# A change to a kernel

A Trainium2 kernel in raw Bass. Each change is traced through the code before it is run; then its result is given, and at the end why.

## The inputs

From the reference program:

~~~python
D_MODEL = 1024
BATCH = 1
SEQ = 256
DEPTH = 2
MIX_WIDTH = D_MODEL
SSD_HEADS = 8
SSD_HEAD_DIM = 64
SSD_INNER = SSD_HEADS * SSD_HEAD_DIM
SSD_GROUPS = 2
SSD_STATE = 128
SSD_CONV = 4
SSD_CHUNK = 256
SSD_XBC = SSD_INNER + 2 * SSD_GROUPS * SSD_STATE
SC_HEADS = 4
SC_HEAD_DIM = 64
SC_WIDTH = SC_HEADS * SC_HEAD_DIM
SC_CONV = 3
NSA_HEADS = 4
NSA_HEAD_DIM = 64
NSA_WIDTH = NSA_HEADS * NSA_HEAD_DIM
NSA_KV = NSA_HEAD_DIM
CMP_BLOCK = 32
CMP_STRIDE = 16
CMP_HIDDEN = 128
SEL_BLOCK = 64
SEL_TOPK = 16
SEL_LOCAL = 2
WINDOW = 512
Q_BLOCK = 128
ROPE_THETA = 10000.0
D_FF = 2752
FFN_CONV = 3
EPS = 1e-6
NEG = -1e30
FORCE = 1e9
IN_SIZES = (SSD_INNER, SSD_XBC, SSD_HEADS, SC_WIDTH, SC_WIDTH, SC_WIDTH, NSA_WIDTH,
            NSA_KV, NSA_KV, NSA_KV, NSA_KV, NSA_KV, NSA_KV, 3 * NSA_HEADS)
N_IN = sum(IN_SIZES)
GRID_W = 64
CTX_LEN = 256
N_MIXERS = 4
N_MOD = 9
D_FF_2 = 2816
ROPE_BASE = 10000.0
ROPE_DIM = 64
NEG_INF = -1e30
MLA_HEADS = 8
MLA_Q_RANK = 512
MLA_NOPE = 128
def setup_inputs(seed=0):
    out = dict(first_inputs(seed))
    for name, value in second_inputs(seed + 1).items():
        if name != "x":
            out[name + "_2"] = value
    return out
def setup_inputs(seed=0):
    import zlib
    import numpy as np
    out = dict(_drawn_inputs(seed))
    spreads = {}
    factors = {'ssd_d': 5.875,
     'ssd_norm_w': 3.509,
     'cmp_k_pos': 8.0,
     'cmp_v_pos': 8.0,
     'ffn_norm_w': 3.17,
     'ffn_conv_b': 3.16,
     'final_norm_w': 2.776,
     'mod_b_2': 2.872,
     'norm_g_2': 8.0,
     'final_norm_g_2': 2.802,
     'mla_q_norm_2': 8.0,
     'mla_kv_norm_2': 8.0,
     'swa_sink_2': 8.0}
    for name, (base, spread) in spreads.items():
        noise = np.random.default_rng([zlib.crc32(name.encode()), seed]).standard_normal(out[name].shape)
        drawn = base * np.exp(spread * noise) if base else spread * noise
        out[name] = jnp.asarray(drawn.astype(out[name].dtype))
    for name, factor in factors.items():
        out[name] = (out[name] * factor).astype(out[name].dtype)
    return out
~~~

## The kernel

This version passes the check below. Parts that the changes do not touch are left out, as marked.

~~~python
from contextlib import ExitStack
import concourse.bass as bass
import numpy as np
from concourse import mybir
F32 = mybir.dt.float32
F32R = mybir.dt.float32r
ALU = mybir.AluOpType
ACT = mybir.ActivationFunctionType
AXX = mybir.AxisListType.X
P = 128
DM = 1024
KD = DM // P
T = 256
# ... lines 14 to 32 left out
HALF_FF = 11
DOWN = HALF_FF * P
# ... lines 35 to 37 left out
MOD_FIRST, MOD_COUNT = {"mod": 0}, {"mod": MOD_PANELS}
# ... lines 39 to 43 left out
def ffn_stages(name):
    return [(name + "_up0", HALF_FF, PANEL), (name + "_down0", KD, DOWN),
            (name + "_up1", HALF_FF, PANEL), (name + "_down1", KD, DOWN)]
STAGES += ffn_stages("m0a") + [("mla_down", 4, PANEL), ("mla_o", 4, PANEL)] + ffn_stages("m0b") + ffn_stages("m1a")
STAGES += [("swa_qkv", 7, PANEL), ("swa_o", 4, PANEL), ("m1b_up", FF2_TILES, PANEL), ("m1b_down", 2 * KD, DOWN)]
# ... lines 49 to 64 left out
for _name, _steps in ([("l0_down", [*range(0, 14, 2), 13, 15]), ("l1_in", IN_ORDER[6:9:2]), ("l1_out", range(1, 2)),
                       ("l1_down", range(0, 8, 2))]
                      + [("m0a_up0", range(HALF_FF)), ("m0a_down0", range(4)), ("m0a_up1", range(HALF_FF)),
                         ("m0b_up0", range(HALF_FF)), ("m0b_up1", range(HALF_FF)),
                         ("m1a_up0", range(HALF_FF)), ("m1a_up1", range(7))]):
# ... lines 70 to 79 left out
STREAM = ([(name, count, width, True) for name, count, width in STAGES] + [("mod", MOD_PANELS, KD * MODW, False)]
# ... lines 81 to 83 left out
for (_name, _n), _k in SPLIT_AT.items():
    ORDER.append((_name, _n, WIDTH[_name]))
    ORDER += [(n, j, PANEL) for n, j in WHOLE_AFTER.get((_name, _n), ())]
    ORDER += [("mod", g, DM) for g in _mods.get(_k, ())]
# ... lines 88 to 95 left out
    out, at = {}, 0
# ... lines 97 to 112 left out
        self.at = {}
    def take(self, name, n):
        base = self.at.get(name, 0)
        self.at[name] = base + n
        return base
class Chain:
    def __init__(self, eng, sem):
        self.eng, self.sem, self.n = eng, sem, 0
    def __call__(self, ins):
        self.n += 1
        ins.then_inc(self.sem, 1)
        self.eng.wait_ge(self.sem, self.n)
def raw_slot(name, n):
    return RAW_AT[name, n] % RAW
def landed_value(name, n):
    return RAW_AT[name, n] // RAW * 16 + 16
def half_used(name, n):
    return name.endswith("_in") and n == 1, (name.endswith("_in") and n == 2) or (name == "swa_qkv" and n in (4, 5))
def landed_part(name, n, x):
    first, blocks = half_used(name, n)
    if blocks:
        return x[:, 0:PANEL].rearrange("p (t k c) -> p t k c", t=2, k=KD)[:, :, :, 0:64]
    return x[:, 0:KD * P if first else WIDTH[name]]
def split_part(name, n, x):
    first, blocks = half_used(name, n)
# ... lines 138 to 143 stand in the diff
    ctx = ExitStack()
    with ctx:
        bytes_at = [nc.sbuf_base + 31 & ~31]
        def sb(name, shape, dt=F32, at=None):
            off = bytes_at[0] if at is None else at
            size = 4 * int(np.prod(shape[1:])) + 31 & ~31
            if at is None:
                bytes_at[0] += size
            assert off + size <= nc.sbuf_usable_end, name
            return nc.alloc_sbuf_tensor_at("sb_" + name, shape, dt, offset=off)
        sems = {}
        def S(name):
            if name not in sems:
                sems[name] = ctx.enter_context(nc.semaphore(name))
            return sems[name]
        raw = [sb(f"raw{s}", [P, PANEL]) for s in range(RAW)]
        w_hi = [sb(f"w_hi{s}", [P, PANEL], F32R) for s in range(HALVES)]
        w_lo = [sb(f"w_lo{s}", [P, PANEL], F32R) for s in range(HALVES)]
        res = sb("res", [P, KD, 2 * T])
        H = bytes_at[0]
        bytes_at[0] += 32768
        h_wide = [sb(f"h_{n}", [P, KD, 2 * T], F32R, at=H + 16384 * i) for i, n in enumerate(("hi", "lo"))]
        h_thin = [sb(f"hx_{n}", [P, KD, T], F32R, at=H + 8192 * i) for i, n in enumerate(("hi", "lo"))]
        raw_in = [sb(f"raw_{n}", [P, KD - 1, RAW_W], F32R, at=H + 16384 + 7232 * i) for i, n in enumerate(("hi", "lo"))]
        ropet = sb("ropet", [P, 2, 2 * T], at=H + 16384)
        cbT = sb("cbT", [P, GROUPS, 384], at=H + 20480)
        tpos = sb("tpos", [P, CMP_BLOCK * N_CMP + 20], at=H + 23552)
        tpos_of = tpos[:, 0:CMP_BLOCK * N_CMP].rearrange("p (c i n) -> p c i n", c=2, i=CMP_BLOCK // 2)
        kvr = sb("kvr", [P, T], at=H + 25600)
        kvv = sb("kvv", [P, T], at=H + 28672)
        sct = sb("sct", [P, 2, T], at=H + 26624)
        M = bytes_at[0]
# ... lines 176 to 181 stand in the diff
        params = sb("params", [P, PARAM_W])
        consts = sb("consts", [P, CONST_W])
        modT = sb("modT", [P, LAYERS * N_MOD * KD, 2])
        cond = sb("cond", [P, 2, DM])
        sq = sb("sq", [P, 2, 2 * T])
        sq_sum = sb("sq_sum", [P, 2 * T])
        eps = sb("eps", [P, 1])
        eps_squared = sb("eps_squared", [P, 1])
        first_gain = sb("first_gain", [P, KD])
        root_warm = sb("root_warm", [P, 1])
        gate_shift = sb("gate_shift", [P, 2])
        rstd = sb("rstd", [P, 2 * T])
        inv = {n: sb(f"inv{n}", [P, P]) for n in (1024, 512, 256)}
        A = bytes_at[0]
        bytes_at[0] += 12288
        sbS = sb("sbS", [P, 2, 512], at=A)
        sbP = sb("sbP", [P, 2, 512], at=A + 4096)
        sbPT = sb("sbPT", [P, 2, 512], at=A + 8192)
        nP = sb("nP", [P, 2, 2, 512], at=A)
        nPT = sb("nPT", [P, 2, 512], at=A + 8192)
        decays = [sb(f"decays{i}", [P, 2, 384], at=H + at) for i, at in enumerate((16384, 29696))]
        latP = sb("latP", [P, 2, 2, 512], at=A)
# ... lines 204 to 226 left out
        bank = [ctx.enter_context(nc.psum_tensor(f"bank{b}", [P, 512], F32)) for b in range(8)]
# ... lines 228 to 238 left out
        U, at = region(0, U_TILES, UW)
        xc, at = region(at, 8, T)
        xdt, at = region(at, 2, INNER)
        yss = U[:, 0:4, PAD:UW]
        nsa_y = U[:, 4:6, PAD:UW]
        krq, at = region(at, 4, T)
        tm, at = region(at, 2, TM)
        acsT, at = region(at, T)
        nPCT, at = region(at, 2, P)
        lat_hi = sb("lat_hi", [P, 6, 512], F32R, at=M)
        lat_lo = [sb(f"lat_lo{i}", [P, 3, 512], F32R, at=H + 16384 * i + 10240) for i in range(2)]
        key_rope, at = region(6 * 512, 512)
# ... lines 251 to 259 left out
        swP = sb("swP", [P, 2, 2, 512], at=M)
        swPT = sb("swPT", [P, 2, 2, 512], at=M + 8192)
        sq_q, at = region(KD * 2 * T, 8, T)
        sq_qrot, at = region(at, 8, T)
        sq_k, at = region(at, SWA_KV, 512)
        sq_v, at = region(at, 4, T)
# ... lines 266 to 271 left out
        def lat_unit(u):
            p, b = u // 4, u % 4
            return p, b, slice(b * P, (b + 1) * P), 512 if b < 2 else T
# ... lines 275 to 282 left out
        def mod(l, c, k, s):
            q = (l * N_MOD + c) * KD + k
            return modT[:, q, s:s + 1]
# ... lines 286 to 293 left out
        halves = (slice(0, 64), slice(64, P))
        def nsa_unit(u):
            i, b = u // 2, u % 2
            return i, b, slice(b * P, (b + 1) * P), (b + 1) * P
        def swa_unit(u):
            return u // 2, u % 2, slice(u % 2 * P, (u % 2 + 1) * P), halves
# ... lines 300 to 303 left out
        def _(sp):
            for half in range(2):
                sp.dma_start(res[:, 4 * half:4 * half + 4, 0:T], xT[:, 4 * half:4 * half + 4, :]).then_inc(S(f"x_in{half}"), 16)
            sp.sem_inc(S("raw_free"), RAW)
            for k, (name, n, width) in enumerate(ORDER):
# ... lines 309 to 312 left out
                if (name, n) == ("l0_out", 0):
                    sp.dma_start(res[:, :, T:2 * T], ctxT).then_inc(S("ctx_in"), 16)
# ... lines 315 to 317 left out
                if name == "mod":
# ... lines 319 to 326 left out
            for n in inv:
                nc.gpsimd.memset(inv[n][:, :], 1.0 / n).then_inc(S("fills"), 1)
            nc.gpsimd.memset(eps[:, :], EPS).then_inc(S("fills"), 1)
            nc.gpsimd.memset(eps_squared[:, :], EPS * EPS).then_inc(S("fills"), 1)
            squares_at, added = 0, 0
            for squares, adds, a, b in NORMS:
                for k in range(1, adds + 1):
                    pool.wait_ge(S("norm_sq"), squares_at + k + 1)
                    if added:
                        pool.wait_ge(S("sq_added"), added)
                    nc.gpsimd.tensor_tensor(sq_sum[:, a:b], sq[:, k % 2, a:b], sq_sum[:, a:b],
                                            ALU.add).then_inc(S("sq_added"), 1)
                    added += 1
                squares_at += squares
        @block.tensor
        def _(pe):
            tally = Tally()
            take = tally.take
            def mm(out, lhsT, rhs, start, stop):
                return nc.tensor.matmul(out, lhsT, rhs, start=start, stop=stop, skip_group_check=True)
            def mm3(out, w, x, start, stop):
                (wh, wl), (xh, xl) = w, x
# ... lines 349 to 354 stand in the diff
                return w_hi[slot], w_lo[slot]
            def whole(name, n):
                slot = raw_slot(name, n)
                pe.wait_ge(S(f"landed{slot}"), landed_value(name, n))
                return raw[slot]
            def both(pair, *index):
                return tuple(x[index] for x in pair)
            def cols(w, a, n=P):
                return both(w, slice(None), slice(a, a + n))
            def norm(K, N, const, at=0, o=7):
                b = take("norm_sq", K)
                a = take("sq_added", max(K - 2, 0))
                c = take("rms_done", 1)
                if c:
                    pe.wait_ge(S("rms_done"), c)
                pe.wait_ge(S("norm_sq"), b + K - 1)
                if K > 2:
                    pe.wait_ge(S("sq_added"), a + K - 2)
                mm(bank[o][:, at:at + N], inv[const][:, :], sq_sum[:, at:at + N], True, False)
                pe.wait_ge(S("norm_sq"), b + K)
                mm(bank[o][:, at:at + N], inv[const][:, :], sq[:, (K - 1) % 2, at:at + N], False,
                   True).then_inc(S("norm_sum"), 1)
            def norm_by_stream():
# ... lines 378 to 380 left out
                def one(s):
                    at = slice(s * T, (s + 1) * T)
# ... lines 383 to 400 left out
            def split_input(N, K=KD):
                per = N // T
                b = take("norm_split", K * per)
                def ready(k=K - 1):
                    pe.wait_ge(S("norm_split"), b + (k + 1) * per)
# ... lines 406 to 411 left out
            def first_panels(name, order, ready, sums):
                ws = {}
                for s in order:
                    at = slice(s * T, (s + 1) * T)
                    for n in range(2):
                        if s == order[0]:
                            ws[n] = panel(name, FIRST.get(name, (0, 1))[n])
                        for k in range(KD):
                            if n == 0:
                                ready(s, k)
                            for half in range(2):
                                last = mm3(bank[2 * n + half][:, at], cols(ws[n], (half * KD + k) * P),
                                           both(h_wide, slice(None), k, at), k == 0, k == KD - 1)
# ... lines 425 to 428 left out
            def project_by_stream(name, ready):
# ... lines 430 to 432 left out
                for n in range(KD // 2):
                    w = panel(name, n)
                    for s, at in ((0, slice(0, T)), (1, slice(T, 2 * T))) if n == KD // 2 - 1 else ((0, slice(0, 2 * T)),):
                        for t in range(2):
# ... lines 437 to 442 left out
                            for k in range(KD):
                                if m == s == 0:
                                    ready(k)
                                last = mm3(o[:, at], cols(w, (t * KD + k) * P), both(h, slice(None), k, at),
# ... lines 447 to 454 left out
            def down_by_stream(name, mid_base):
                b = take("res_done", KD + 2)
                sums = norm_by_stream()
                f = [hidden(x, 2 * T) for x in (f_hi, f_lo)]
                def tile(m, w, k, at, s=0):
                    return mm3(part_bank(m, s)[:, at], cols(w, k * P), both(f, slice(None), k, at), k == 0, k == HALF_FF - 1)
                ws = []
                for m in range(KD):
# ... lines 463 to 465 left out
                    for k in range(HALF_FF):
                        if m == 0 and k in (0, HALF_FF - 1):
                            pe.wait_ge(S("ff_mid"), mid_base + HALF_FF - (0 if k else 1))
                        last = tile(m, ws[m], k, slice(0, 2 * T if m < KD - 2 else T))
                    last.then_inc(S("panels_used" if m < KD - 2 else "part_done"), 1)
                for m in (KD - 2, KD - 1):
                    if m == KD - 1:
                        pe.wait_ge(S("res_done"), b + KD - 1)
                    for k in range(HALF_FF):
                        last = tile(m, ws[m], k, slice(T, 2 * T), 1)
                        if m == KD - 2 and k == 5:
                            sums(0)
                    last.then_inc(S("panels_used"), 1)
                return sums
            def project(name, N, ready):
                b = take("res_done", KD)
                h = h_of(N)
                for n in range(KD // 2):
                    w = panel(name, n)
                    for t in range(2):
                        m = 2 * n + t
                        if m >= 2:
                            pe.wait_ge(S("res_done"), b + m - 1)
                        for k in range(KD):
                            if m == 0:
                                ready(k)
                            last = mm3(bank[4 + t][:, 0:N], cols(w, (t * KD + k) * P), both(h, slice(None), k),
                                       k == 0, k == KD - 1)
                        last.then_inc(S("panels_used" if t else "half_panel"), 1)
            def down(name, N, mid_base):
                b = take("res_done", KD)
                f = [hidden(x, N) for x in (f_hi, f_lo)]
                per = 2 * T // N
                for n in range(KD * per):
                    w = panel(name, n)
                    m, part = n // per, n % per
                    if part == 0 and m >= 2:
                        pe.wait_ge(S("res_done"), b + m - 1)
# ... lines 504 to 512 stand in the diff
                h = h_of(N)
                for n in range(first, count):
                    w = panel(name, n)
                    if n >= 2:
                        pe.wait_ge(S(sem), b + n - 1)
                    for half in range(2):
                        o = bank[2 * (n % 2) + half][:, 0:N]
                        for k in range(KD):
                            if ready and n == half == 0:
                                ready(k)
                            last = mm3(o, cols(w, (half * KD + k) * P), both(h, slice(None), k), k == 0, k == KD - 1)
                    last.then_inc(S("panels_used"), 1)
                return b
            def ffn1_raw(l):
                name = f"l{l}_up"
                ready = split_input(T)
                b = take("up_evac", FF1_TILES)
                def step(n, w, half, k, start):
                    return mm3(bank[1 - n % 2][:, half * T:(half + 1) * T], cols(w, (half * KD + k) * P),
                               [x[:, 0:T] for x in raw_of(k)], start, k == KD - 1)
                for n in range(FF1_TILES):
                    w = panel(name, n)
# ... lines 535 to 548 left out
            def ffn2_raw(name):
                ready = split_input(T)
                b = take("ff_mid", FF2_TILES)
                def step(n, w, half, k):
                    return mm3(bank[2 * (n % 2) + half][:, 0:RAW_W], cols(w, (half * KD + k) * P),
# ... lines 554 to 573 left out
            def ffn2_wide(name, sums, order=(0, 1)):
                first_panels(name + "_up0", order, stream_input(order), sums)
                b = up(name + "_up0", HALF_FF, 2 * T, "ff_mid", first=2)
                down(name + "_down0", 2 * T, b)
                b = up(name + "_up1", HALF_FF, 2 * T, "ff_mid")
                return down_by_stream(name + "_down1", b)
            def mixers(l):
# ... lines 581 to 585 left out
                for k in range(KD):
                    ready(k)
                    for tb in range(2):
                        last = mm3(bank[2 + tb][:, 0:T], both(h, slice(None), k, slice(tb * P, (tb + 1) * P)),
                                   cols(w, k * TM, T), k == 0, k == KD - 1)
                last.then_inc(S("panels_used"), 1)
                held = {}
                def in_steps(a, b):
                    for i in range(a, b):
# ... lines 595 to 601 left out
                        last = mm3(in_bank(j)[:, t * T:(t + 1) * T], cols(held[0], (t * KD + k) * P),
                                   both(h, slice(None), k), k == 0, k == KD - 1)
# ... lines 604 to 680 left out
                def head_pair(t):
# ... lines 682 to 685 left out
                    for kb, to, at in ((0, slice(0, T), slice(0, T)), (1, slice(P, T), slice(T, 384))):
# ... lines 687 to 733 left out
                def out_part(n, ks):
                    for t in range(2):
                        for k in ks:
                            if n == t == 0:
                                pe.wait_ge(S("mixed"), m + (1, 2, 3, 4, 5, 6, 7, 8)[(4, 5, 6, 0, 1, 2, 3, 7).index(k)])
                            last = mm3(out_bank(2 * n + t)[:, 0:T], cols(ws[n], (t * KD + k) * P), both(h, slice(None), k),
# ... lines 740 to 805 left out
            for i, n in ((2, 1), (3, 3)):
                w = panel("mla_down", n)
                pe.wait_ge(S("lat_evac"), i - 1)
                for t in range(2 if n < 3 else 1):
                    for k in range(KD):
                        last = mm3(bank[2 * (i % 2) + t][:, :], cols(w, (t * KD + k) * P), both(h, slice(None), k),
# ... lines 812 to 817 left out
            for b4 in range(4):
                blk = slice(b4 * P, (b4 + 1) * P)
# ... lines 820 to 829 left out
            def pair_tile(p, t, w, K, at0, src):
                tile_free(p, t)
                o = pair_bank(p, t)[:, :]
                for k in range(K):
                    wh, wl = cols(w, at0 + k * P)
                    mm(o, wh, lat_hi[:, src + k, :], k == 0, False)
                    mm(o, wl, lat_hi[:, src + k, :], False, False)
                for k in range(K):
                    if p == 0 and t in (0, 4):
                        pe.wait_ge(S("q_low" if t else "kv_low"), k + 1)
                    last = mm(o, cols(w, at0 + k * P)[0], latent_low(src + k), False, k == K - 1)
                return last
            def pair_keys(p):
# ... lines 843 to 849 left out
                for t in range(2, 4):
                    tile_free(p, t)
                    for tb in range(2):
                        b4 = 2 * (t - 2) + tb
                        o, blk = pair_bank(p, t)[:, tb * T:(tb + 1) * T], slice(b4 * P, (b4 + 1) * P)
                        for k in range(2):
                            wh, wl = cols(w, 512 + k * T, T)
                            mm(o, lat_hi[:, 4 + k, blk], wh, k == 0, False)
                            mm(o, lat_hi[:, 4 + k, blk], wl, False, False)
                            last = mm(o, latent_low(4 + k)[:, blk], wh, False, k == 1)
# ... lines 860 to 947 left out
            for n in range(7):
# ... lines 949 to 951 left out
                if n == 0:
                    for k in range(KD):
                        ready(0, k)
                        for t in range(2):
                            last = mm3(bank[0][:, t * T:(t + 1) * T], cols(w, (t * KD + k) * P),
                                       both(h, slice(None), k, slice(0, T)), k == t == 0, k == KD - 1)
                        if k == 2:
                            sums(1)
                for t in range(2) if n else ():
                    if n < 4:
                        for k in range(KD):
                            last = mm3(bank[n % 2][:, t * T:(t + 1) * T], cols(w, (t * KD + k) * P),
                                       both(h, slice(None), k, slice(0, T)), k == 0, k == KD - 1)
                    elif n < 6:
                        if t:
                            continue
                        for k in range(KD):
                            if n == 4:
                                ready(1, k)
                            last = mm3(bank[2 * (n % 2)][:, :], cols(w, k * P), both(h, slice(None), k),
                                       k == 0, k == KD - 1)
                    else:
                        for tb in range(2):
# ... lines 975 to 978 left out
                            for k in range(KD):
                                last = mm3(bank[4 + t][:, tb * T:(tb + 1) * T],
                                           both(h, slice(None), k, slice(c * P, (c + 1) * P)), cols(w, k * T, T),
# ... lines 982 to 1023 left out
        def _(act):
# ... lines 1025 to 1066 left out
            def res_square(N):
                b = take("res_done", KD)
                one = square(KD, lambda k: res[:, k, 0:N], N)
# ... lines 1070 to 1073 left out
            def square_by_stream():
# ... lines 1075 to 1078 left out
                def wide(k):
# ... lines 1080 to 1083 left out
                    run(out[:, :], res[:, k, :], ACT.Square).then_inc(S("norm_sq"), 1)
                def part(k, s):
                    act.wait_ge(S("res_done"), b + KD - 1 + 2 * s + k - (KD - 2))
                    act.wait_ge(S("sq_added"), a + k - 2)
                    run(sq[:, k % 2, s * T:(s + 1) * T], res[:, k, s * T:(s + 1) * T], ACT.Square).then_inc(S("norm_sq"), 1)
# ... lines 1089 to 1092 left out
                return wide, part, root
            def enter(after, tools, shift, first=True, x_done=None, c_half=None):
                _, part, root = tools
                b = take("norm_scaled", 2 * KD)
                def tile(n):
                    s, k = divmod(n, KD)
                    at = slice(s * T, (s + 1) * T)
                    act.wait_ge(S("norm_scaled"), b + n + 1)
                    run(h_wide[0][:, k, at], normed_f[:, k, at], ACT.Identity, bias=mod(*shift, k, s)).then_inc(S("norm_high"), 1)
                part(6, 0)
                part(7, 0)
# ... lines 1104 to 1108 left out
                part(6, 1)
                tile(2)
                tile(3)
                part(7, 1)
# ... lines 1113 to 1123 left out
            def high_input(N, shift=None, K=KD):
# ... lines 1125 to 1127 left out
                for k in range(K):
                    for s, at in streams(N):
                        n += 1
                        act.wait_ge(S("norm_scaled"), b + n)
                        if shift:
                            last = run(h[:, k, at:at + T], normed_f[:, k, at:at + T], ACT.Identity,
                                       bias=mod(*shift, k, s))
# ... lines 1135 to 1137 left out
            def down(name, N, after=None, last=True, begun=0):
                per = 2 * T // N
                tile = res_square(N) if last else take("res_done", KD)
                def body(n, ahead):
                    ahead()
                    if last and n % per == per - 1:
                        tile(n // per)
                sweep(name, KD * per, body, after, last, begun)
            def project_raw(name, after, gain, shifted=False):
                run(root_warm[:, :], eps[:, :], ACT.Sqrt)
                b = take("res_done", KD)
                one, root = square_apart(KD, lambda k: res[:, k, 0:T], T, 7)
                def tile(k):
                    act.wait_ge(S("res_done"), b + k + 1)
                    run(raw_of(k, shifted)[0][:, 0:T], res[:, k, 0:T], ACT.Identity, scale=gain(k)).then_inc(S("norm_high"), 1)
# ... lines 1153 to 1168 left out
            def ffn1(l, after):
# ... lines 1170 to 1173 left out
                fh = hidden(f_hi, T)
# ... lines 1175 to 1177 left out
                def ctx_square(k):
# ... lines 1179 to 1183 left out
                    run(out[:, T:2 * T], res[:, k, T:2 * T], ACT.Square).then_inc(S("norm_sq"), 1)
# ... lines 1185 to 1212 left out
            def down_to_streams(name, after):
# ... lines 1214 to 1218 left out
                def tile(k):
# ... lines 1220 to 1223 left out
                    run(out[:, 0:T], res[:, k, 0:T], ACT.Square)
                    run(out[:, T:2 * T], res[:, k, 0:T], ACT.Square, scale=par("final1", k, k + 1)).then_inc(S("norm_sq"), 1)
                def body(n, ahead):
# ... lines 1227 to 1230 left out
                    if 7 <= n < 7 + KD:
                        k = n - 7
                        act.wait_ge(S("norm_scaled"), sc + k + 1)
                        run(h_wide[0][:, k, T:2 * T], ctx_scaled(k), ACT.Identity,
                            bias=mod(0, 0, k, 1)).then_inc(S("norm_high"), 1)
# ... lines 1236 to 1244 left out
                for k in range(KD):
                    act.wait_ge(S("norm_scaled"), sc + KD + k + 1)
                    run(h_wide[0][:, k, 0:T], normed_f[:, k, 0:T], ACT.Identity,
                        bias=mod(0, 0, k, 0)).then_inc(S("norm_high"), 1)
# ... lines 1249 to 1270 left out
            def ffn2_wide(name, after, shift, **kw):
                up2(name + "_up0", HALF_FF, 2 * T, name + "_down0")
                down(name + "_down0", 2 * T, name + "_up1", last=False)
                up2(name + "_up1", HALF_FF, 2 * T, name + "_down1")
# ... lines 1275 to 1279 left out
            def mixers(l):
# ... lines 1281 to 1368 left out
                def copies(u):
                    W = nsa_unit(u)[3]
                    if u:
                        act.wait_ge(S("nsa_prod"), n0 + u)
                    for h2 in range(2):
                        act.wait_ge(S("nsa_flips"), 2 * (n0 + u) + h2 + 1)
                        run(nPT[:, h2, 0:2 * W], bank[4 + h2][:, 0:2 * W], ACT.Copy)
                    run(nPCT[0:N_CMP, :, :], bank[6 + u % 2][0:N_CMP, P:3 * P].rearrange("p (h t) -> p h t", h=2),
                        ACT.Copy).then_inc(S("nsa_turned"), 1)
# ... lines 1378 to 1395 left out
                ssd_exp(2)
                evacuate(10)
                ssd_gap(3)
                ssd_exp(3)
                ahead(10)
                exps(0)
                squares(0, 1)
                copies(0)
                evacuate(11)
                exps(1)
                out(0)
                squares(2, 3)
                copies(1)
                exps(2)
                out(1)
                ahead(11)
                evacuate(12)
                copies(2)
                exps(3)
                out(2)
                for i in range(2):
                    act.wait_ge(S("sc_ready"), 2 * l + i + 1)
# ... lines 1418 to 1425 stand in the diff
                    run(h_thin[0][:, k, :], yss[:, k, :], ACT.Copy).then_inc(S("ssd_high"), 1)
                out(3)
                nsa_high(1)
                project_raw(L + "_out", L + "_up", lambda k: par(f"ffn_norm{l}", k, k + 1))
            act.wait_ge(S("fills"), 5)
            run(root_warm[:, :], eps[:, :], ACT.Sqrt)
            for k in range(KD):
                act.wait_ge(S(f"x_in{k // 4}"), 16)
                run(first_squares[:, k, :], res[:, k, 0:T], ACT.Square).then_inc(S("first_sq"), 1)
            high("l0_in", 0)
            act.wait_ge(S("norm_sum"), take("norm_sum", 1) + 1)
            run(rstd[:, 0:T], bank[7][:, 0:T], ACT.Sqrt, bias=eps[:, :]).then_inc(S("rms_done"), 1)
            for l in range(LAYERS):
                mixers(l)
                ffn1(l, f"l{l + 1}_in" if l + 1 < LAYERS else "m0a_up0")
            ffn2_wide("m0a", "mla_down", (0, 3))
            panel_done("mla_down", 2)
            for t in range(2):
                last = run(lat[:, 4 + t, :], bank[t][:, :], ACT.Copy)
            last.then_inc(S("lat_evac"), 1)
            high("mla_down", 1)
            act.wait_ge(S("lat_evac"), 1)
# ... lines 1448 to 1581 left out
            project_raw("swa_o", "m1b_up", lambda k: mod(1, 7, k, 0), True)
            ffn2_raw("m1b")
        @block.vector
        def _(dve):
# ... lines 1586 to 1596 left out
            def mod_chunk(g):
                if g == 0:
                    dve.wait_ge(S("cond_act"), 4)
                slot = raw_slot("mod", g)
                dve.wait_ge(S(f"landed{slot}"), landed_value("mod", g))
                dve.wait_ge(S("raw_free"), RAW_AT["mod", g] + RAW)
# ... lines 1603 to 1610 left out
            def mod_part(name, n, s):
                [g] = MOD_STEPS[name, n]
                slot = raw_slot("mod", g)
                if s == 0:
                    dve.wait_ge(S(f"landed{slot}"), landed_value("mod", g))
                else:
                    dve.wait_ge(S("raw_free"), RAW_AT["mod", g] + RAW)
# ... lines 1618 to 1642 left out
            def low_input(gain, shift=None):
# ... lines 1644 to 1646 left out
                for n in range(KD + 2):
                    if n < KD:
                        V.scalar_tensor_tensor(normed_f[:, n, 0:T], res[:, n, 0:T], gain(n), rstd[:, 0:T], ALU.mult,
                                               ALU.mult).then_inc(S("norm_scaled"), 1)
                    if n >= 2:
                        k = n - 2
                        dve.wait_ge(S("norm_high"), b + k + 1)
                        input_low(normed_f[:, k, 0:T], h_thin, k, slice(0, T), shift and mod(*shift, k, 0))
# ... lines 1655 to 1662 left out
            def enter(after, gate_of, gain, shift, landed, first=True, x_done=None, c_half=None):
# ... lines 1664 to 1666 left out
                def add(k, s):
                    at = slice(s * T, (s + 1) * T)
                    landed(k, s)
                    V.scalar_tensor_tensor(res[:, k, at], part_bank(k, s)[:, at], mod(*gate_of, k, s), res[:, k, at],
# ... lines 1671 to 1674 left out
                def scaled(n):
                    s, k = divmod(n, KD)
                    at = slice(s * T, (s + 1) * T)
                    V.scalar_tensor_tensor(normed_f[:, k, at], res[:, k, at], gain(k, s), rstd[:, at], ALU.mult,
                                           ALU.mult).then_inc(S("norm_scaled"), 1)
                def split_low(n):
                    s, k = divmod(n, KD)
                    at = slice(s * T, (s + 1) * T)
                    dve.wait_ge(S("norm_high"), b + n + 1)
                    input_low(normed_f[:, k, at], h_wide, k, at, mod(*shift, k, s))
# ... lines 1685 to 1725 left out
                return V.tensor_tensor(lo, src, hi.bitcast(F32), ALU.subtract)
            def residual_plain(k, src):
                return V.tensor_tensor(res[:, k, 0:T], src, res[:, k, 0:T], ALU.add)
            def residual_mod(k, b, l, c, N):
                for s, at in streams(N):
                    last = V.scalar_tensor_tensor(res[:, k, at:at + T], bank[b][:, at:at + T], mod(l, c, k, s),
                                                  res[:, k, at:at + T], ALU.mult, ALU.add)
                return last
            def add_tile(k, N, gate_of, at=None):
                b = 4 + k % 2
                ins = residual_mod(k, b, *gate_of, N) if gate_of else residual_plain(k, (at(k) if at else bank[b])[:, 0:N])
                ins.then_inc(S("res_done"), 1)
            def project(name, N, after, gate_of=None, at=None):
                hp = take("half_panel", KD // 2)
                def body(n, ahead):
                    dve.wait_ge(S("half_panel"), hp + n + 1)
                    add_tile(2 * n, N, gate_of, at)
                    panel_done(name, n)
                    add_tile(2 * n + 1, N, gate_of, at)
                    ahead()
                sweep(name, KD // 2, body, after, defer=True)
            def down(name, N, after, gate_of=None, last=True):
# ... lines 1748 to 1755 stand in the diff
                name = f"l{l}"
                link(V.memset(ucv[:, :, :, 0:2], 0.0))
                cb = take("conv_begun", FF1_TILES)
                ga = take("gate_act", FF1_TILES)
                mh = take("mid_high", FF1_TILES)
                take("ff_mid", FF1_TILES)
                steps = take("dve_tap", 3 * FF1_TILES)
                w0 = PARAMS[f"ffn_conv{l}"][0]
                fh, fl = hidden(f_hi, T), hidden(f_lo, T)
                def product(n):
                    dve.wait_ge(S("gate_act"), ga + n + 1)
                    V.tensor_tensor(prod[:, n % 2 * T:(n % 2 + 1) * T], sil[:, n % 2, 0:T], cva[:, n % 2, 1, :],
                                    ALU.mult).then_inc(S("product_ready"), 1)
                def mid_low(n):
                    dve.wait_ge(S("mid_high"), mh + n + 1)
                    V.tensor_tensor(fl[:, n, :], prod[:, n % 2 * T:(n % 2 + 1) * T], fh[:, n, :].bitcast(F32),
                                    ALU.subtract).then_inc(S("ff_mid"), 1)
                def tile(n, ahead):
                    j = n % 2
                    panel_done(name + "_up", n)
                    r = rstd[:, 0:T].unsqueeze(1).to_broadcast([P, 2, T])
                    V.tensor_tensor(ucv[:, j, :, 2:2 + T], bank[1 - j][:, :].rearrange("p (a t) -> p a t", a=2), r,
# ... lines 1778 to 1802 left out
            def down_to_streams(name, after):
# ... lines 1804 to 1807 left out
                def split_low(n):
                    k, at = n % KD, slice(T, 2 * T) if n < KD else slice(0, T)
                    dve.wait_ge(S("norm_high"), b + n + 1)
                    input_low(ctx_scaled(k) if n < KD else normed_f[:, k, at], h_wide, k, at, mod(0, 0, k, 1 if n < KD else 0))
                def body(n, ahead):
                    if n % 2:
                        panel_done(name, n)
                        add_tile(n // 2, T, None)
                    if 7 <= n < 7 + KD:
                        k = n - 7
                        V.scalar_tensor_tensor(ctx_scaled(k), res[:, k, T:2 * T], mod(0, 1, k, 1), rstd[:, T:2 * T], ALU.mult,
# ... lines 1819 to 1836 left out
                for n in range(KD + 2):
                    if n < KD:
                        V.scalar_tensor_tensor(normed_f[:, n, 0:T], res[:, n, 0:T], first_gain[:, n:n + 1], rstd[:, 0:T],
# ... lines 1840 to 1844 left out
                for k in range(KD):
                    V.scalar_tensor_tensor(res[:, k, 0:T], res[:, k, 0:T], par("final1", k, k + 1), rstd[:, T:2 * T],
                                           ALU.mult, ALU.mult).then_inc(S("final1"), 1)
                dve.wait_ge(S("final1"), KD)
            def up2(name, count, N, after):
                ga = take("gate_act", count)
                mb = take("ff_mid", count)
                fh, fl = hidden(f_hi, N), hidden(f_lo, N)
# ... lines 1853 to 1871 left out
            def project_raw(name, after, gain, gate_of=None, at=None):
# ... lines 1873 to 1875 left out
                def raw_low(k):
                    dve.wait_ge(S("norm_high"), b + k + 1)
                    hi, lo = (x[:, 0:T] for x in raw_of(k, gate_of))
                    V.scalar_tensor_tensor(lo, res[:, k, 0:T], gain(k), hi.bitcast(F32), ALU.mult,
                                           ALU.subtract).then_inc(S("norm_split"), 1)
                def body(n, ahead):
                    dve.wait_ge(S("half_panel"), hp + n + 1)
                    add_tile(2 * n, T, gate_of, at)
# ... lines 1884 to 1888 left out
                    add_tile(2 * n + 1, T, gate_of, at)
# ... lines 1890 to 1898 left out
            def ffn2_raw(name, l, c):
                ga = take("gate_act", FF2_TILES)
                mb = take("ff_mid", FF2_TILES)
                fh, fl = hidden(f_hi, T), hidden(f_lo, T)
# ... lines 1903 to 1925 left out
            def ffn2_wide(name, l, c, after, shift, **kw):
                up2(name + "_up0", HALF_FF, 2 * T, name + "_down0")
                mod_half(l, c)
                down(name + "_down0", 2 * T, name + "_up1", (l, c), last=False)
                up2(name + "_up1", HALF_FF, 2 * T, name + "_down1")
                for m in range(KD - 2):
                    panel_done(name + "_down1", m)
                    add_tile(m, 2 * T, (l, c))
# ... lines 1934 to 1940 left out
                enter(after, (l, c), lambda k, s: mod(shift[0], shift[1] + 1, k, s), shift, landed, **kw)
# ... lines 1942 to 1950 left out
            def mixers(l):
# ... lines 1952 to 2001 left out
                def keys():
# ... lines 2003 to 2017 left out
                    for c, kv in enumerate((kvr, kvv)):
                        tok = kv[:, :].rearrange("p (n j) -> p j n", j=CMP_STRIDE)
                        for half in range(2):
                            i = slice(8 * half, 8 * half + 8)
# ... lines 2022 to 2033 left out
                def short_conv(t):
                    cc = U[:, U_SCC + t, :]
                    w = par(f"sc_w{l}", 3 * t, 3 * t + 3)
                    o = sct[:, t, :]
                    dve.wait_ge(S("in_evac"), e + 12)
                    link(V.tensor_tensor(cc[:, PAD:UW], cc[:, PAD:UW], U[:, U_SCH + t, PAD:UW], ALU.mult))
                    link(V.tensor_scalar(o, cc[:, 3:3 + T], w[:, 2:3], None, ALU.mult))
                    link(V.scalar_tensor_tensor(o, cc[:, 2:2 + T], w[:, 1:2], o, ALU.mult, ALU.add))
                    link(V.scalar_tensor_tensor(o, cc[:, 1:1 + T], w[:, 0:1], o, ALU.mult, ALU.add))
                def short_gate(t):
                    dve.wait_ge(S("in_evac"), e + 13)
                    V.tensor_tensor(sct[:, t, :], sct[:, t, :], U[:, U_SCB + t, PAD:UW], ALU.mult).then_inc(S("sc_ready"), 1)
                def in_low(j):
                    low(f"l{l}_in", IN_ORDER[j])
                def in_mod(j):
                    chunks(f"l{l}_in", IN_ORDER[j])
                in_low(2)
                dt_biased()
                in_low(3)
                in_low(4)
                dt_soft()
                in_low(5)
                keys()
                in_low(6)
                queries()
                conv(0)
                in_low(7)
                conv(1)
                conv(2)
                conv(3)
                cu = take("cumulated", 1)
                dve.wait_ge(S("cumulated"), cu + 1)
                V.tensor_copy(acs[:, :, :], bank[5][:, 0:16].rearrange("p (b h) -> p b h", b=2))
# ... lines 2067 to 2077 stand in the diff
                    V.tensor_copy(kc[rows, h2, :], bank[6][rows, 160:160 + N_CMP])
                V.tensor_copy(vc[:, :], bank[6][0:N_CMP, 192:256]).then_inc(S("kv_ready"), 1)
                in_mod(6)
                if l == 0:
                    conditions(8, 12)
                in_low(9)
                conv(6)
                conv(7)
                if l == 0:
                    conditions(12, 16)
                in_low(10)
                d, n0 = 4 * l, 4 * l
                causal = con("causal").rearrange("p (b t) -> p b t", b=2)
                cadd = con("cmp_add").rearrange("p (b t) -> p b t", b=2)
                keep = con("cmp_keep").rearrange("p (b t) -> p b t", b=2)
                tri = con("tri").rearrange("p (b t) -> p b t", b=2)
                def maxes(u):
                    dve.wait_ge(S("nsa_scored"), n0 + u + 1)
                    s, q, b, W = stat[:, u % 2, :], u % 2, u % 2, nsa_unit(u)[3]
                    for h2 in range(2):
                        for r in range(2):
                            at = 3 * h2 + 1 + r
# ... lines 2100 to 2145 left out
                for tb in range(2):
                    dve.wait_ge(S("x_turned"), 2 * l + tb + 1)
                    d8 = dt.rearrange("p (b h) -> p b h", b=2)[:, tb, :].unsqueeze(2).to_broadcast([P, HEADS, 64])
                    V.tensor_tensor(xdt[:, tb, :].rearrange("p (h d) -> p h d", h=HEADS),
                                    bank[4 + tb][:, :].rearrange("p (h d) -> p h d", h=HEADS), d8,
                                    ALU.mult).then_inc(S("xdt_ready"), 1)
                decay_scores(0)
                decay_scores(1)
                if l:
                    mod_part("l1_in", IN_ORDER[8], 0)
                mats(0)
                if l:
                    mod_part("l1_in", IN_ORDER[8], 1)
                mats(1)
                in_low(11)
                out(0)
                mats(2)
                out(1)
                mats(3)
                maxes(0)
                out(2)
                out(3)
# ... lines 2168 to 2176 stand in the diff
                low(f"l{l}_out", 0)
                short_gate(0)
                short_gate(1)
                probs(3)
                mixed_low(0)
                mixed_low(1)
                low(f"l{l}_out", 1)
                mixed_low(2)
                rms(4, T)
                y2 = take("ssd_high", 4)
                for k in range(4):
                    V.scalar_tensor_tensor(yss[:, k, :], yss[:, k, :], par(f"ssd_norm{l}", k, k + 1), rstd[:, 0:T],
                                           ALU.mult, ALU.mult).then_inc(S("ssd_scaled"), 1)
                for k in range(4):
                    dve.wait_ge(S("ssd_high"), y2 + k + 1)
                    V.tensor_tensor(h_thin[1][:, k, :], yss[:, k, :], h_thin[0][:, k, :].bitcast(F32),
                                    ALU.subtract).then_inc(S("mixed"), 1)
                mixed_low(3)
                project_raw(f"l{l}_out", f"l{l}_up", lambda k: par(f"ffn_norm{l}", k, k + 1), at=out_bank)
            for k in range(2, KD):
                dve.wait_ge(S("first_sq"), k + 1)
                out = first_squares[:, k % 2, :]
# ... lines 2199 to 2277 left out
            for n in range(KD // 2 - 1):
                dve.wait_ge(S("half_panel"), hp + n + 1)
                add_tile(2 * n, 2 * T, (0, 5))
                panel_done("mla_o", n)
                add_tile(2 * n + 1, 2 * T, (0, 5))
# ... lines 2283 to 2289 left out
            enter("m0b_up0", (0, 5), lambda k, s: mod(0, 7, k, s), (0, 6), landed, first=False)
# ... lines 2291 to 2358 left out
            project_raw("swa_o", "m1b_up", lambda k: mod(1, 7, k, 0), (1, 5))
            ffn2_raw("m1b", 1, 8)
            normed(KD, T, lambda k: res[:, k, 0:T], lambda k: normed_f[:, k, 0:T], lambda k: par("final2", k, k + 1),
                   "final_out")
def tiles_of(w):
    K, M = w.shape
    k, m = -(-K // P), -(-M // P)
    full = np.zeros((k * P, m * P), np.float32)
    full[:K, :M] = w
# ... lines 2368 to 2384 left out
        at, w = CONSTS[name]
# ... lines 2386 to 2413 left out
def kernel(**inputs):
# ... lines 2415 to 2419 left out
        at, w = PARAMS[name]
# ... lines 2421 to 2428 left out
    for l in range(LAYERS):
# ... lines 2430 to 2458 left out
        for j, s in enumerate("ab"):
# ... lines 2460 to 2463 left out
            if (l, s) == (1, "b"):
                w["m1b_up"], w["m1b_down"] = gv, dn
            else:
                for part in range(2):
                    w[f"m{l}{s}_up{part}"] = gv[part * HALF_FF:(part + 1) * HALF_FF]
                    w[f"m{l}{s}_down{part}"] = dn[part::2]
# ... lines 2470 to 2512 left out
~~~

## The check

Each version is built for the chip and then run in the instruction-level simulator with its race detector on. The run must end, and the outputs must be finite and agree with the reference within bounds. A version can fail by a data race, a semaphore race, a deadlock, NaN or inf, wrong values, a read of memory that it has not written, or a refusal by the build. The simulator fills memory that was never written with NaN and refuses most reads of bytes that still belong to an earlier tile.

## Change 1, to the kernel above

~~~diff
--- before.py
+++ after.py
@@ -138,6 +138,8 @@
     if blocks:
         return x[:, 0:KD * P].rearrange("p (k t c) -> p t k c", k=KD, t=2)
     return x[:, 0:KD * P if first else WIDTH[name]]
+def pair_tile_of(name, m):
+    return name == "m1b_down" and m < KD - 1
 def half_slot(name, n):
     return SPLIT_AT[name, n] % HALVES
 def two_blocks(nc, xT, ctxT, params_d, consts_d, weights, out_d):
@@ -176,6 +178,7 @@
         bytes_at[0] += 4 * 22 * 512
         f_hi = sb("f_hi", [P, HALF_FF * 512], F32R, at=M)
         f_lo = sb("f_lo", [P, HALF_FF * 512], F32R, at=M + 4 * HALF_FF * 512)
+        f_pair = sb("f_pair", [P, 2, 2 * HALF_FF, T], F32R, at=M)
         mid = sb("mid", [P, 22 * 512], at=M)
         normed_f = sb("normed", [P, KD, 2 * T], at=M)
         first_squares = sb("first_squares", [P, KD, T], at=M + 16384)
@@ -349,6 +352,10 @@
                 mm(out, wh, xh, start, False)
                 mm(out, wh, xl, False, False)
                 return mm(out, wl, xh, False, stop)
+            def mm_beside(out, w, pair, start, stop):
+                wh, wl = w
+                mm(out, wh, pair, start, False)
+                return mm(out[:, 0:T], wl, pair[:, 0, :], False, stop)
             def panel(name, n):
                 pe.wait_ge(S("raw_free"), RAW_AT[name, n] + 1 + RAW)
                 slot = half_slot(name, n)
@@ -504,9 +511,11 @@
                     for k in range(HALF_FF):
                         if n < per and k in (0, HALF_FF - 2, HALF_FF - 1):
                             pe.wait_ge(S("ff_mid"), mid_base + part * HALF_FF + (k + 1 if k else HALF_FF - 2))
-                        last = mm3(bank[4 + m % 2][:, 0:N], cols(w, k * P),
-                                   both(f, slice(None), part * HALF_FF + k),
-                                   part == 0 and k == 0, part == per - 1 and k == HALF_FF - 1)
+                        at, edges = part * HALF_FF + k, (part == 0 and k == 0, part == per - 1 and k == HALF_FF - 1)
+                        if pair_tile_of(name, m):
+                            last = mm_beside(bank[4 + m % 2][:, :], cols(w, k * P), f_pair[:, :, at, :], *edges)
+                        else:
+                            last = mm3(bank[4 + m % 2][:, 0:N], cols(w, k * P), both(f, slice(None), at), *edges)
                     last.then_inc(S("panels_used"), 1)
             def up(name, count, N, sem, ready=None, first=0):
                 b = take(sem, count)
@@ -1418,8 +1427,8 @@
                     run(h_thin[0][:, 4 + i, :], sct[:, i, :], ACT.Copy).then_inc(S("mix_high"), 1)
                 ahead(12)
                 nsa_high(0)
+                copies(3)
                 root_y()
-                copies(3)
                 high_y = take("ssd_scaled", 4)
                 for k in range(4):
                     act.wait_ge(S("ssd_scaled"), high_y + k + 1)
@@ -1748,8 +1757,13 @@
                 per = 2 * T // N
                 def body(n, ahead):
                     if n % per == per - 1:
+                        m = n // per
                         panel_done(name, n)
-                        add_tile(n // per, N, gate_of)
+                        if pair_tile_of(name, m):
+                            low_half = bank[4 + m % 2][:, T:2 * T]
+                            link(V.scalar_tensor_tensor(res[:, m, 0:T], low_half, mod(*gate_of, m, 0), res[:, m, 0:T],
+                                                        ALU.mult, ALU.add))
+                        add_tile(m, N, gate_of)
                     ahead()
                 sweep(name, KD * per, body, after, defer=last)
             def ffn1(l, after):
@@ -2067,11 +2081,11 @@
                 for at in (0, 32):
                     last = V.tensor_copy(acsT[at:at + HEADS, :], bank[5][at:at + HEADS, T:2 * T])
                 last.then_inc(S("acs_ready"), 1)
+                in_low(8)
                 if l == 0:
                     conditions(0, 8)
                 conv(4)
                 conv(5)
-                in_low(8)
                 ck = take("cmp_kv", 1)
                 dve.wait_ge(S("cmp_kv"), ck + 1)
                 for h2, rows in enumerate(halves):
@@ -2168,9 +2182,9 @@
                 probs(0)
                 maxes(1)
                 in_low(12)
-                short_conv(0)
                 probs(1)
                 maxes(2)
+                short_conv(0)
                 short_conv(1)
                 probs(2)
                 maxes(3)
~~~

### Trace

1. The hunks, in order.
 - `pair_tile_of`: true for `m1b_down` with m 0..6.
 - `f_pair`: [P, 2, 22, T] F32R at M, an alias over `f_hi`/`f_lo`.
 - `mm_beside`: one matmul of `wh` on both halves into 512 columns, one of `wl` on the high half into columns 0:T.
 - PE `down`: banks 4 and 5 at full width for the pair tiles.
 - ACT mixers: `copies(3)` now precedes `root_y()`; it touches banks 4, 5, 7, `nPT`, `nPCT` and `nsa_turned`.
 - DVE `down`: an extra linked `scalar_tensor_tensor` that adds bank columns T:2T into `res`.
 - DVE mixers: `in_low(8)` moves ahead of `conditions(0, 8)`, `conv(4)` and `conv(5)`.
 - DVE mixers: `short_conv(0)` moves behind `probs(1)` and `maxes(2)`; it touches `sct` and `U`.

2. Does `f_pair` name the bytes that the writers fill? `f_hi` holds 11*512 = 5632 floats from M, and `f_lo` starts at M + 4*5632. In `f_pair` the step of dim 1 is 22*256 = 5632 floats. Tile k in `hidden(f_hi, T)`, used as `fh[:, n, :]` with T columns, lies at k*256. So `f_pair[:, 0, k]` is high tile k and `f_pair[:, 1, k]` is low tile k. The size is 2*22*256*4 = 45056 bytes, equal to the reserved 4*22*512. The body of `hidden` is left out, but its T-wide shape is fixed by its uses.

3. Are both halves written before the read? For n = 0 the waits on `ff_mid` are base+9 at k=0, base+10 at k=9 and base+11 at k=10. For n = 1 they are base+20, base+21 and base+22. At n=0, k=8 nine tiles are needed and nine are waited for; at n=1, k=10 it is 22. In the printed sibling `ffn1`, `ff_mid` counts the low write that follows a wait on `mid_high`; the m1b form is left out, but the old `mm3` read the same high and low tiles behind the same waits. From n = 2 on all 22 are ready.

4. Accumulation bits. The first `mm` has start=True and writes all 512 columns, so the bank's bits are cleared and then set on every column. The `wl` matmul has start=False and adds in 0:T. At part 0, k=1 the next wide matmul adds in both halves. At part 1, k=10 the same holds, with stop on the `wl` one. The Trainium skill's PSUM page says that stop changes nothing on the chip. Columns 0:T end as wh*xh + wl*xh, and T:2T as wh*xl; their sum is the old `mm3` value.

5. Operand legality. The output is 512 fp32, one bank exactly. The moving operand is [P, 2, 256] with unit inner step and 512 elements, and its partitions come from dim 0. The output is given as [P, 512] against a two-dim moving pattern. Could the builder compare shapes rather than counts? No printed line uses such a mixture, and the Trainium skill does not say; element counts agree. This stays a small open risk.

6. DVE side for m = 0: `panel_done(name, 1)` comes first, as before, then `low_half` = bank 4 columns 256:512 times `mod(1, 8, 0, 0)` plus `res`. One input is in PSUM, the other in SBUF, and the scalar is a [P, 1] column. `Chain.__call__` increments and waits, so the second read of `res` in `add_tile` follows the first write. `residual_mod` then adds bank[0:256] with the same gate, and only that one raises `res_done`. The gate is linear, so the two additions give the full term. The `res_done` count stays one per tile.

7. Bank reuse. PE at m=2 waits for `res_done` b+1, which tile 0's second read raises; both reads of bank 4 are in order by then, since the first was waited for. At m=6 the wait is b+5, tile 4 done. At m=7 `pair_tile_of` is false on both engines, so `mm3` fills bank 5 columns 0:T and only `add_tile` reads. At m=0 the `ff_mid` wait follows DVE's earlier work on `swa_o`. The m1b up tiles use banks 0..3. No second reader of the upper halves of banks 4 and 5 in `m1b_down` is printed.

8. ACT swap. `copies(3)` waits on `nsa_prod` n0+3 and on `nsa_flips` up to 2*(n0+3)+2. The flips need DVE's `probs(3)`. Does anything before `probs(3)` need `root_y`? DVE runs `low(..., 0)`, `short_gate(0)`, `short_gate(1)`, `probs(3)`; the gates need `in_evac` e+13, from `evacuate(12)`, already issued. `rms(4, T)` comes after `probs(3)` and `mixed_low(2)`. That side has no cycle.

9. PE side of the same swap. `norm` waits for the previous `rms_done` only, not its own. Could unit 3's flips be held behind y's `rms_done`, because `copies(3)` reads bank[7] columns 128:384 and `norm` defaults to bank 7? With that bank and that guard the swap would deadlock. The bank is a parameter (`o=7`) and `square_apart` also takes it as an argument, so another bank is possible. The PE order and `root_y` are left out; no printed line closes or opens this cycle.

10. What `root_y` writes is presumably `rstd`, read by `rms`-dependent work later on DVE. Running it later only delays that. `nPT` and `nPCT` are reused under the same `nsa_prod` wait, so the move does not weaken their guard.

11. `in_low(8)` earlier. It needs ACT's high part of step 8 and a free half slot. A cycle needs ACT to wait on `conditions(0, 8)`, `conv(4)` or `conv(5)` before that high part, or PE to wait on them before freeing the slot. The convolutions 6 and 7 still come after the `cmp_kv` wait and `in_low(9)`, so a PE step that needs all of 4..7 cannot be what frees the slot. The ACT order here is left out. The relative order of `low` and `mod` steps is unchanged: `in_low(7)`, `in_low(8)`, `in_mod(6)`, so any raw-slot release keeps its sequence unless `conditions` releases one, which nothing printed suggests.

12. `short_conv(0)` later. Its four links are internal. Its products reach `short_gate(0)`, still behind `short_conv(1)`. ACT waits for `sc_ready` after `exps(3)` and `out(2)`, and `exps(3)` already depends on `maxes(3)`, behind both convolutions. `sct` spans H+26624..28672, clear of `kvr`, `kvv` and `decays[1]` at H+29696. `probs(1)` next to `maxes(2)` is an old adjacency. `in_low(12)` next to `probs(1)` is new, one writing weights and the other the probabilities, so no value passes between them.

13. Weighing. The new arithmetic is consistent in bytes, bits, semaphores and gate. The riskiest new access is the second read-modify-write of `res[:, m, 0:T]`, closed by `link(...)`; the upper-half bank read is closed by the PE wait on `res_done`. What remains open is a deadlock through left-out ACT or PE order, and a builder shape check. No printed line shows a fault, so the forecast is a pass.

Verdict before the run: it passes the check (chance of passing: 77 in 100).

### Result

The version read memory that it had not written, or went out of bounds.

~~~text
RuntimeError: Attempt to read data for sbuf tensor sb_f_pair_72 (id: 29) accessed memory that's potentially conflicting with
  - sb_f_hi_70 (line 155, 
~~~

## Trying a fix

The message refuses a read through `sb_f_pair_72`, id 29, because its bytes potentially conflict with `sb_f_hi_70`. Line 155, attached to the latter, is the `return nc.alloc_sbuf_tensor_at(...)` of `sb`; the rest of the list is cut. The change allocates `f_pair` as a third tensor at M. The gated products are still written through `hidden(f_hi, T)` and `hidden(f_lo, T)`, and `mm_beside` then reads `f_pair[:, :, at, :]`. Step 2's arithmetic holds: low tiles start 5632 floats after high ones. Matching addresses do not make the alias an owner of the written data. A repair must make writers and pair reader use one allocation. Slicing `f_hi` and `f_lo` from it keeps every writer as it is and still lets one operand span both halves. No other new cross-tensor alias is printed.

~~~diff
--- before.py
+++ after.py
@@ -177,7 +177,8 @@
         M = bytes_at[0]
         bytes_at[0] += 4 * 22 * 512
-        f_hi = sb("f_hi", [P, HALF_FF * 512], F32R, at=M)
-        f_lo = sb("f_lo", [P, HALF_FF * 512], F32R, at=M + 4 * HALF_FF * 512)
-        f_pair = sb("f_pair", [P, 2, 2 * HALF_FF, T], F32R, at=M)
+        f_both = sb("f_both", [P, 2 * HALF_FF * 512], F32R, at=M)
+        f_hi = f_both[:, 0:HALF_FF * 512]
+        f_lo = f_both[:, HALF_FF * 512:2 * HALF_FF * 512]
+        f_pair = f_both[:, :].rearrange("p (h k t) -> p h k t", h=2, k=2 * HALF_FF)
         mid = sb("mid", [P, 22 * 512], at=M)
         normed_f = sb("normed", [P, KD, 2 * T], at=M)
~~~

All three names now address one tensor, so `mm_beside` reads what the high and low writers filled, at unchanged bytes and in unchanged space. `f_hi` and `f_lo` become access patterns, which the left-out `hidden` must accept; likely it only slices and rearranges. Reaching the `m1b_down` read shows that the earlier reorderings did not deadlock. The wide matmul's shapes and the final values remain to be proved, a moderate risk. Chance of passing: 82 in 100.

The patched version passed the check.

The pass confirms that one allocation satisfies the ownership check, and that the 512-column output with the [P, 2, 256] operand gives right values; the patched version was not run on a chip. The patch only quiets the check: addresses, waits and instructions stay as before. It gives up nothing of the change. The forecast guessed at the left-out `hidden`, and the build accepted the sliced names. The three reorderings were never run alone.

## Why change 1 failed

The deciding rule is the check's own: most reads, a matmul's operand among them, must go through the allocation that wrote the bytes. Before the change, `mm3` read `f_hi` and `f_lo` themselves, and the printed lines that use `normed_f`, an older alias at M, write and read it under its own name. The objection is the checker's alone: the Trainium skill's SBUF page says that an operand is a start address with steps, and both versions give the same ones.

The trace in hindsight. Step 2's arithmetic is right, but the step stopped too early. It asked "Does `f_pair` name the bytes that the writers fill?" and answered with addresses alone: "`f_pair[:, 0, k]` is high tile k". It took equal addresses for a legal read, although step 1 had called `f_pair` "an alias over `f_hi`/`f_lo`". The three `sb(...)` lines, each ending in `alloc_sbuf_tensor_at`, together with the check's sentence about bytes that belong to an earlier tile, would have shown the refusal. Step 3 repeated the gap: it proved that the data is ready, not that it is readable under that name. Step 13 then called the second access to `res` the riskiest and said that no printed line shows a fault; that is false, since the `f_pair` line and its read in `mm_beside` are printed.

Step 5's shape question is answered by the patched version, which passes with the same 512-column output against a [P, 2, 256] operand. The possible deadlocks of steps 9 and 11 rest on orders that the patch leaves unchanged, and the patched version passed. Step 10's "presumably `rstd`" was a guess about an unprinted body.

To carry over. When a change adds a second allocation over live bytes so as to read them in another shape, check which allocation's name wrote them; for most reads matching addresses and waits do not satisfy this simulator, whereas a view of one allocation does.
